# A change to a kernel

A Trainium2 kernel in Tile. Each change is traced through the code before it is run; then its result is given, and at the end why.

## The inputs

From the reference program:

~~~python
D_MODEL = 1024
BATCH = 1
SEQ = 512
DEPTH = 1
PLE_DIM = 256
N_HEADS = 8
HEAD_DIM = 64
N_KV_HEADS = 2
HEADS_PER_GROUP = N_HEADS // N_KV_HEADS
L_CMP = 32
D_STRIDE = 16
CMP_HIDDEN = 256
L_SLC = 64
N_SEL = 16
WINDOW = 512
Q_BLOCK = 128
N_BUCKETS = 32
MAX_EXACT = N_BUCKETS // 2
MAX_DISTANCE = 128
D_CONV = D_MODEL // 2
CONV_WIDTH = 31
D_FF = 2816
FFN_CONV_WIDTH = 3
EPS = 1e-6
NEG = -1e30
FORCE = 1e4
N_CONV_IN = 2 * D_CONV
N_Q = N_HEADS * HEAD_DIM
N_KV = 6 * N_KV_HEADS * HEAD_DIM
N_NSA_GATE = 3 * N_HEADS
N_MERGE = 2 * D_MODEL
N_IN = N_CONV_IN + N_Q + N_KV + N_NSA_GATE + N_MERGE
kernel_name = "hybrid_conformer_nsa_gated_block"
_first_inputs = setup_inputs
_narrow_inputs = setup_inputs
~~~

The reference program's inputs, by name, type and shape:

~~~text
x: float32 [1, 512, 1024]
p: float32 [1, 1, 512, 256]
rel_bias: float32 [32, 8]
norm_mix: float32 [1, 1024]
w_in: float32 [1, 1024, 4376]
conv_dw_w: float32 [1, 31, 512]
conv_dw_b: float32 [1, 512]
conv_ln_g: float32 [1, 512]
conv_ln_b: float32 [1, 512]
w_conv_out: float32 [1, 512, 1024]
cmp_pe_k: float32 [1, 32, 64]
cmp_pe_v: float32 [1, 32, 64]
w_ck1: float32 [1, 2048, 256]
w_ck2: float32 [1, 256, 64]
w_cv1: float32 [1, 2048, 256]
w_cv2: float32 [1, 256, 64]
w_attn_out: float32 [1, 512, 1024]
w_out: float32 [1, 1024, 1024]
norm_ffn: float32 [1, 1024]
w_up: float32 [1, 1024, 5632]
ffn_dw_w: float32 [1, 3, 5632]
ffn_dw_b: float32 [1, 5632]
w_down: float32 [1, 2816, 1024]
norm_ple: float32 [1, 1024]
w_ple_gate: float32 [1, 1024, 1024]
w_ple: float32 [1, 256, 1024]
norm_final: float32 [1024]
~~~

## The kernel

This version passes the check below. Parts that the changes do not touch are left out, as marked.

~~~python
import math
from contextlib import ExitStack
import numpy as np
import concourse.bass as bass
import concourse.tile as tile
from concourse import mybir
from concourse._compat import with_exitstack
F32 = mybir.dt.float32
F32R = mybir.dt.float32r
AF = mybir.ActivationFunctionType
ALU = mybir.AluOpType
AX = mybir.AxisListType
P = 128
S = 512
D = 1024
NT = S // P
KC = D // P
NH = 8
DH = 64
NG = 2
HPG = 4
NCMP = 31
L_CMP = 32
D_CONV = 512
CONV_W = 31
D_FF = 2816
NF = D_FF // P
PLE = 256
EPS = 1e-6
BIG = 1e30
ACT_SCALED = ((2,), (0,), (0, 1), (0, 1, 2))
N_BEFORE = 21
LATE = 2
PARTS = 2
X_AT = 6
CMP_AT = 9
Z_NAMES = "01cv2kKA3BCD"
SCORE_AT = {1: ((0, 1, 2, 3),), 2: ((0, 1), (2, 3)), 3: ((0, 1), (2,), (3,)), 4: ((0, 1), (2,), (3,), ())}
SCALE_AT = {1: ((0, 1, 2, 3),), 2: ((0, 1, 2, 3), ()), 3: ((0, 1), (2, 3), ()), 4: ((0, 2), (1, 3), (), ())}
CAT_WAIT = 1
TAPS_Z = (0.63, 0.63, 0.63, 0.63, 0.63, 0.63, 0.63, 0.63, 0.63, 0.63, 0.63, 0.71, 0.63, 0.63, 0.63, 0.63, 0.72, 0.72, 0.64, 0.7, 0.7, 0.7, 0.7, 0.7)
TAIL = (0, 0.41, 0.03, 0.41, 0.72, 0.86, 0.86, 0.72, 0.34, 0.36, 1.24, 0.86, 1.0, 0.86, 0.86, 0.86, 0.86, 0.86)
FILL = (2.0, 2.08, 2.08, 2.08, 2.08, 1.76, 1.8, 2.08, 1.29, 2.42, 2.42, 2.42, 2.42, 2.05, 2.09, 2.29, 1.86, 2.09)
N_STEPS = (1, 2, 3, 4)
ORDER = [(t, g, b) for t in (3, 2, 1, 0) for g in range(NG) for b in range(2)]
TAPS = (0.53, 0.94, 0.94, 0.94, 0.94, 0.9, 0.9, 0.9, 0.9, 2.1, 1.57, 2.63, 2.1, 0.7, 0.7, 0.7, 0.7, 0.74)
WARM = 3
WJ = 528
VL = 656
C_U = 0
C_Q = 1024
C_KV = 1536
C_NG = 2304
C_MG = 2328
def _t5_bucket(n):
    n = np.maximum(n, 0)
    nf = np.maximum(n, 16).astype(np.float32)
    large = 16 + (np.log(nf / np.float32(16)) / np.float32(math.log(8.0)) * np.float32(16)).astype(np.int32)
    return np.where(n < 16, n, np.minimum(large, 31))
def _constants():
    i = np.arange(VL)
    dist = 511 - i
    neg_onehot = np.zeros((33, VL), np.float32)
    bucket = np.where(dist >= 0, _t5_bucket(dist), 32)
    neg_onehot[bucket, i] = -1.0
    ident = np.eye(P, dtype=np.float32)
    cmask = (np.arange(P)[:, None] >= 16 * np.arange(8)[None, :] + 31).astype(np.float32)
    return neg_onehot, np.ascontiguousarray(np.concatenate([ident, cmask], axis=1))
@with_exitstack
def block_kernel(ctx: ExitStack, tc: tile.TileContext, x, p, rel_bias, norm_mix, w_in, conv_dw_w, conv_dw_b,
                 conv_ln_g, conv_ln_b, w_conv_out, cmp_pe_k, cmp_pe_v, w_ck1, w_ck2, w_cv1, w_cv2,
                 w_attn_out, w_out, norm_ffn, w_up, ffn_dw_w, ffn_dw_b, w_down, norm_ple, w_ple_gate,
                 w_ple, norm_final, neg_onehot, consts_in, out):
    nc = tc.nc
    pool = lambda name, bufs, **kw: ctx.enter_context(tc.tile_pool(name=name, bufs=bufs, **kw))
    cst = pool("cst", 1)
    sb = pool("sb", 1)
    psum = pool("psum", 1, space=bass.MemoryType.PSUM)
    dram = pool("dram", 1, space=bass.MemoryType.DRAM)
    PHASE_TAGS = (("A", "B", "VV", "W", "accX", "aT", "oT"),
                  ("x2", "hf", "ppT", "ple", "tt", "second", "gain"))
    phases = [tc.tile_pool(name=name, bufs=1, reuse_waits="tile") for name in ("mixers", "channels")]
    phase = [phases[0].__enter__(), None]
    def next_phase():
        phases[0].__exit__(None, None, None)
        phase[:] = None, ctx.enter_context(phases[1])
    ctx.enter_context(tc.manual_schedule())
    def ps(shape=(P, 512)):
        return psum.tile(list(shape), F32, name="ps", tag="ps", bufs=8)
    def work(name, shape, dtype=F32, tag=None, bufs=1):
        tag = tag or name
        home = next((p_ for p_, tags in zip(phase, PHASE_TAGS) if tag in tags), sb)
        return home.tile(list(shape), dtype, name=name, tag=tag, bufs=bufs)
    def f32(ap):
        return ap.bitcast(F32)
    def hi_of(dst, src, scale=1.0):
        nc.scalar.activation(dst, src, AF.Copy, scale=scale)
    def lo_of(dst, src, hi, engine=nc.vector):
        engine.tensor_tensor(dst, src, f32(hi), op=ALU.subtract)
    def cols(w, k0, nk, c0, n):
        return w[k0 * P:(k0 + nk) * P, c0:c0 + n].rearrange("(k p) n -> p k n", p=P)
    def mm_w(o, hl, j, cs, a_hi, a_lo, start, stop):
        nc.tensor.matmul(o, hl[:, 0, j, cs], a_hi, start=start, stop=False)
        nc.tensor.matmul(o, hl[:, 0, j, cs], a_lo, start=False, stop=False)
        nc.tensor.matmul(o, hl[:, 1, j, cs], a_hi, start=False, stop=stop)
    def mm_block(o, hl, j0, a, start):
        for k in range(4):
            nc.tensor.matmul(o, hl[:, 0, j0 + k, :], a[:, 0, k, :], start=start and k == 0, stop=False, skip_group_check=True)
            nc.tensor.matmul(o, hl[:, 0, j0 + k, :], a[:, 1, k, :], start=False, stop=False, skip_group_check=True)
            nc.tensor.matmul(o, hl[:, 1, j0 + k, :], a[:, 0, k, :], start=False, stop=k == 3, skip_group_check=True)
    def mm_a(o, a_hi, a_lo, w_hi, w_lo, start, stop):
        nc.tensor.matmul(o, a_hi, w_hi, start=start, stop=False)
        nc.tensor.matmul(o, a_hi, w_lo, start=False, stop=False)
        nc.tensor.matmul(o, a_lo, w_hi, start=False, stop=stop)
    pieces = []
    def z_piece(c0):
        pieces.append((("z", c0), [cols(w_in, 0, KC, c0, P)], KC, P, "whl"))
    def cmp_piece(kv, q):
        pieces.append((("cmp", kv, q), [cols((w_ck1, w_cv1)[kv], 4 * q, 4, 0, 256)], 4, 256, None))
    ple = {}
    def rows_pieces(name, w, ks):
        for n in range(2):
            for i in range(0, len(ks), 2):
                nk = len(ks[i:i + 2])
                pieces.append(((name, n, ks[i]), [cols(w, ks[i], nk, 512 * n, 512)], nk, 512, "whl"))
    def ple_piece(n):
        pieces.append((("ple", n), [cols(w_ple, 0, 2, 512 * n, 512)], 2, 512, "whl"))
    def glu_pieces(c):
        return [C_U + D_CONV + c * P, C_U + c * P]
    by_name = {"c": [C_KV], "v": [C_KV + P], "k": [C_KV + 2 * P], "K": [C_KV + 4 * P]}
    by_name.update({str(c): glu_pieces(c) for c in range(4)})
    by_name.update({"ABCD"[c]: [C_Q + c * P] for c in range(4)})
    Z_ORDER = [c0 for name in Z_NAMES for c0 in by_name[name]] + [C_MG + m * P for m in range(16)]
    CMP_AFTER = CMP_AT
    for i, c0 in enumerate(Z_ORDER):
        z_piece(c0)
        if CMP_AFTER <= i < CMP_AFTER + 8:
            cmp_piece((i - CMP_AFTER) // 4, (i - CMP_AFTER) % 4)
    MIX_ORDER = tuple((name, m2) for name in ("co", "ao") for m2 in range(4))
    for name, m2 in MIX_ORDER:
        w = w_conv_out if name == "co" else w_attn_out
        pieces.append(((name, m2), [cols(w, 0, 4, 256 * m2, 256)], 4, 256, "whl"))
    rows_pieces("out", w_out, list(range(KC)))
    def up_raw(f):
        pieces.append((("11raw", f), [cols(w_up, 0, KC, f * P, P)], KC, P, "first"))
        pieces.append((("22raw", f), [cols(w_up, 0, KC, (NF + f) * P, P)], KC, P, "second"))
    def up_sums(*names):
        for name, f in names:
            pieces.append(((name, f), None, 4 if name == "22" else KC, P, "add" if name in ("a", "b") else "sum"))
    FFN_GROUPS = ((0, 8), (8, 16), (16, NF))
    for f0, f1 in FFN_GROUPS:
        for f in range(f0, f1):
            if f == 0:
                up_raw(0)
                up_sums(("a", 0), ("b", 0))
                up_raw(1)
                up_sums(("a", 1))
                ple_piece(0)
                up_sums(("11", 0), ("11", 1), ("t12", 0), ("t12", 1), ("b", 1), ("t34", 0), ("22", 0))
                continue
            if f + 1 < NF:
                up_raw(f + 1)
                up_sums(("a", f + 1), ("b", f + 1), ("11", f + 1))
            up_sums(("t34", f))
            if f + 1 < NF:
                up_sums(("t12", f + 1))
            up_sums(("22", f))
        rows_pieces("down%d" % f0, w_down, list(range(f0, f1)))
    ple_piece(1)
    rows_pieces("gate", w_ple_gate, list(range(KC)))
    CUT = 4
    class Stream:
        limit, parts = CUT, 1
        adds = 2
        dmas = cuts = taken = raws = wholes = seconds = hls = call = 0
        def __init__(self):
            self.raw, self.hl, self.asked, self.stages = {}, {}, {}, []
            self.block, self.sums = {}, {}
        def pump(self, force=False):
            while self.stages:
                self.work()
            while self.cuts < self.dmas and (force or self.asked[self.cuts] < self.call):
                i = self.cuts
                key, _, a, b, tag = pieces[i]
                if tag in ("first", "second"):
                    self.blocks(key[1], self.raw[i], tag)
                elif tag == "add":
                    if self.stages or not self.adds:
                        break
                    self.adds -= 1
                    self.add(*key)
                elif tag == "sum":
                    src, at = self.sums[key]
                    if self.hls >= self.limit or self.call < at:
                        break
                    hl = work("whl", (P, 2, a, b), F32R, tag="whl", bufs=CUT)
                    self.hl[i] = hl
                    self.cut(hl, src, a, nc.gpsimd if key[0] == "22" else nc.vector)
                    self.hls += 1
                    self.seconds -= key[0] == "22"
                    self.raws -= key[0] == "11"
# ... lines 202 to 209 left out
                self.cuts += 1
            while self.dmas < len(pieces):
                i = self.dmas
                key, srcs, a, b, tag = pieces[i]
                if tag in ("sum", "add"):
                    self.asked[i] = self.call
                    self.dmas += 1
                    continue
                if key == ("ple", 0):
                    ple[0] = work("ple", (P, NT, 512))
                    raw = ple[0][:, 2:4, :]
                else:
# ... lines 222 to 242 left out
        def blocks(self, f, raw, tag):
            for name, j in zip(("11", "21") if tag == "first" else ("12", "22"), (0, 4)):
                self.block[name, f] = raw[:, j:j + 4]
            if tag == "first":
                self.sums["11", f] = raw, self.call
            else:
                self.sums["22", f] = raw[:, 4:8], self.call
        def add(self, name, f):
            to = work("tt", (P, KC, P), tag="tt", bufs=3)
            at = lambda name: self.block[name, f]
            sub = lambda to, x_, y_: nc.gpsimd.tensor_tensor(to, x_, y_, op=ALU.subtract)
            if name == "a":
                t1, t2 = to[:, 0:4], to[:, 4:8]
                self.block["t2", f] = t2
                sub(t1, at("12"), at("11"))
                sub(t2, at("22"), t1)
                self.sums["t12", f] = to, self.call + 1
            else:
                sub(to[:, 4:8], at("21"), at("t2"))
                sub(to[:, 0:4], at("22"), at("12"))
                self.sums["t34", f] = to, self.call + 1
        def cut(self, hl, raw, a, engine=nc.vector):
            n = self.parts
            ks = [slice(a * j // n, a * (j + 1) // n) for j in range(n)]
            for j in range(n + 1):
                def stage(j=j):
                    if j < n:
                        hi_of(hl[:, 0, ks[j]], raw[:, ks[j]])
                    if j:
                        lo_of(hl[:, 1, ks[j - 1]], raw[:, ks[j - 1]], hl[:, 0, ks[j - 1]], engine)
                self.stages.append(stage)
            self.work()
        def work(self):
            if self.stages:
                self.stages.pop(0)()
        def take(self, *key):
            while pieces[self.taken][4] in ("first", "second", "add"):
                self.taken += 1
            i = self.taken
            assert pieces[i][0] == key, (pieces[i][0], key)
            if i >= self.cuts - 2:
                while self.stages:
                    self.work()
            self.taken += 1
            for _ in range(9):
                if self.cuts <= i:
                    self.pump(force=True)
                    while self.stages:
                        self.work()
            return self.hl[i] if pieces[i][4] is not None else self.raw[i]
        def done(self):
            self.hls -= 1
        def done_raw(self):
            self.wholes -= 1
    st = Stream()
    x_rows = x.rearrange("(t p) d -> t p d", p=P)
    xt = []
    def load_x(t):
        xt.append(work("xin", (P, D), tag="act", bufs=8))
        nc.sync.dma_start(xt[t], x_rows[t])
    def load_gain(g):
        gb = work("gain", (P, D), tag="gain") if phase[1] else work("gain", (P, D), tag="oT", bufs=2)
        nc.sync.dma_start(gb, bass.AP(tensor=g.tensor, offset=g.offset, ap=[[0, P], [1, D]]))
        return gb[:, 0:512], gb[:, 512:D]
    VNG = ((0, 3), (3, 3), (6, 2))
    vraw = work("vraw", (P, KC, 280), tag="B", bufs=2)
    def load_vng(k0, nk):
        nc.sync.dma_start(vraw[:, k0:k0 + nk, 0:P], cols(w_in, k0, nk, C_KV + 3 * P, P))
        nc.sync.dma_start(vraw[:, k0:k0 + nk, P:280], cols(w_in, k0, nk, C_KV + 5 * P, P + 24))
    grow = work("grow", (1, D), tag="act", bufs=8)
    nc.sync.dma_start(grow, norm_mix.unsqueeze(0))
    load_x(0)
    ci = cst.tile([P, P + 8], F32, name="ci")
# ... lines 316 to 323 left out
    load_x(3)
    st.pump()
    sg = cst.tile([P, NT, 3 * NH], F32, name="sg")
    mhalf = cst.tile([P, 1], F32, name="mhalf")
    nc.gpsimd.memset(mhalf, -0.5)
    ones = work("ones", (1, P), tag="sc", bufs=2)
    nc.gpsimd.memset(ones, 1.0)
    gain = [ps(), ps()]
    for n in range(2):
        nc.tensor.matmul(gain[n], ones, grow[:, n * 512:(n + 1) * 512], start=True, stop=True)
    warm = ps()
    for _ in range(WARM):
        nc.tensor.matmul(warm[:, :P], ones, grow[:, 0:P], start=True, stop=True)
    nc.scalar.activation(sg[:, 0, 0:1], mhalf, AF.Sigmoid)
    class Norm:
        def __init__(self, row, gain):
            self.row, self.gain = row, gain
            self.ss = work("ss", (P, 3), tag="ss", bufs=8)
        def half(self, n):
            return self.row[:, n * 512:(n + 1) * 512]
        def square_sum(self, i, n):
            junk = work("junk", (P, 512), tag="tmp", bufs=3)
            nc.scalar.activation(junk, self.half(n), AF.Square, scale=D ** -0.5, accum_out=self.ss[:, i:i + 1])
        def first(self):
            self.square_sum(0, 0)
            nc.gpsimd.tensor_scalar(self.ss[:, 1:2], self.ss[:, 0:1], EPS, None, op0=ALU.add)
        def second(self):
            self.square_sum(2, 1)
            self.finish()
        def finish(self):
            ss = self.ss
            self.rs = work("rstd", (P, 1), tag="rstd", bufs=4)
            nc.gpsimd.tensor_tensor(self.rs, ss[:, 2:3], ss[:, 1:2], op=ALU.add)
            nc.gpsimd.tensor_tensor(self.rs, self.rs, mhalf, op=ALU.pow)
        def rows(self, halves=False):
            if halves:
                self.h = [work("hhalf", (P, 512), tag="S", bufs=8) for _ in range(2)]
            else:
                h = work("hrow", (P, 2, 512), tag="pT", bufs=2)
                self.h = [h[:, n] for n in range(2)]
            for n in range(2):
                nc.vector.scalar_tensor_tensor(self.h[n], self.half(n), self.rs, self.gain[n],
                                               op0=ALU.mult, op1=ALU.mult)
        def to_T(self, hT, t):
            for n in range(2):
                pt = ps((P, 4, P))
                for k in range(4):
                    nc.tensor.transpose(pt[:, k, :], self.h[n][:, k * P:(k + 1) * P], ident)
                ks, ts = slice(4 * n, 4 * n + 4), slice(t * P, (t + 1) * P)
                hi_of(hT[:, 0, ks, ts], pt)
                lo_of(hT[:, 1, ks, ts], pt, hT[:, 0, ks, ts])
    def vec_rows(name, parts):
        R = sum(a.shape[0] for a in parts)
# ... lines 377 to 381 left out
        v = cst.tile([P, R], F32, name=name)
        def turn():
            pt = ps((P, P))
            nc.tensor.transpose(pt[:, :R], nat[:R, :], ident[:R, :R])
            nc.vector.tensor_copy(v, pt[:, :R])
# ... lines 387 to 389 left out
    VV = work("VV", (P, NT, 2 * NG, 2, DH), F32R, tag="VV")
    vng_w, vng_o = [], {}
    def vng_cut(i, engine):
        k0, nk = VNG[i]
        hl = work("vhl", (P, 2, nk, 280), F32R, tag="whl", bufs=CUT)
        hi_of(hl[:, 0], vraw[:, k0:k0 + nk])
        engine.tensor_tensor(hl[:, 1], vraw[:, k0:k0 + nk], f32(hl[:, 0]), op=ALU.subtract)
        vng_w.append(hl)
        st.hls += 1
# ... lines 399 to 414 left out
    norms = [Norm(xt[t], gain) for t in range(NT)]
    def norm_in(t):
        norms[t].first()
        norms[t].second()
        norms[t].rows()
    rel = cst.tile([33, NH], F32, name="rel")
# ... lines 421 to 462 left out
    half_gb = cst.tile([P, 8], F32, name="half_gb")
# ... lines 464 to 467 left out
    W = work("W", (P, NH, WJ), tag="W")
    vdram = dram.tile([16, NH, VL], F32, name="vdram")
    def bias_table():
        vrow = work("vrow", (NH, VL), tag="act", bufs=8)
        for c0, c1 in ((0, 512), (512, VL)):
            pv = ps()
            nc.tensor.matmul(pv[:NH, :c1 - c0], rel, oh[:, c0:c1], start=True, stop=True)
            nc.scalar.activation(vrow[:, c0:c1], pv[:NH, :c1 - c0], AF.Copy)
        return vrow
    def bias_store(vrow):
        nc.sync.dma_start(vdram.rearrange("c h i -> h c i"), vrow.unsqueeze(1).to_broadcast([NH, 16, VL]))
    def bias_load():
        for a in range(0, P, 16):
            nc.sync.dma_start(W[a:a + 16], bass.AP(tensor=vdram.tensor, offset=vdram.offset + 127 - a,
                                                   ap=[[NH * VL - 1, 16], [VL, NH], [1, WJ]]))
            yield
    def z_chunk(c0, evac):
        st.pump()
        hl = st.take("z", c0)
        o = ps()
        for k in range(KC):
            mm_w(o, hl, k, slice(0, P), hT[:, 0, k, :], hT[:, 1, k, :], k == 0, k == KC - 1)
            if k % 2 == 1:
                st.work()
            yield
        st.done()
        evac(o)
    KQ = work("KQ", (P, 2, 2, NG, S), F32R, tag="B", bufs=2)
    QQ = work("QQ", (P, NH, S), F32R, tag="B", bufs=2)
    def k_evac(b, o):
        halves = (slice(0, DH), slice(DH, P))
        for g in range(NG):
            hi_of(KQ[halves[0], b, 0, g, :], o[halves[g], :])
        for g in range(NG):
            lo_of(KQ[halves[0], b, 1, g, :], o[halves[g], :], KQ[halves[0], b, 0, g, :])
        for part in range(2):
            for g in range(NG):
                hi_of(KQ[halves[1], b, part, g, :], f32(KQ[halves[0], b, part, g, :]))
    def q_evac(c, o):
        halves = (slice(0, DH), slice(DH, P))
        for r in range(2):
            hi_of(QQ[halves[0], 2 * c + r, :], o[halves[r], :], -0.125)
        for r in range(2):
            nc.vector.scalar_tensor_tensor(QQ[halves[1], 2 * c + r, :], o[halves[r], :], -0.125,
                                           f32(QQ[halves[0], 2 * c + r, :]), op0=ALU.mult, op1=ALU.subtract)
    KCt = cst.tile([P, 2, NG, 32], F32R, name="KCt")
    VC = cst.tile([32, NG, 2, DH], F32R, name="VC")
    nc.gpsimd.memset(f32(KCt), 0.0)
    nc.gpsimd.memset(f32(VC), 0.0)
    peT = cst.tile([P, 2, L_CMP], F32, name="peT")
    w2k = cst.tile([P, 2, 2, DH], F32, name="w2k")
    w2v = cst.tile([P, 2, DH], F32, name="w2v")
    def load_pe():
        pe_nat = work("pe_nat", (L_CMP, 2, NG, DH), tag="sc", bufs=2)
        for g in range(NG):
            nc.sync.dma_start(pe_nat[:, 0, g, :], cmp_pe_k)
            nc.sync.dma_start(pe_nat[:, 1, g, :], cmp_pe_v)
        return pe_nat
    def turn_pe(pe_nat):
        pe_ps = ps((P, 2, L_CMP))
        for kv in range(2):
            nc.tensor.transpose(pe_ps[:, kv, :], pe_nat[:, kv].rearrange("l g d -> l (g d)"), ident[:L_CMP, :L_CMP])
        nc.vector.tensor_copy(peT, pe_ps)
    def load_w2():
        for a in range(2):
            nc.sync.dma_start(w2k[:, :, a, :], w_ck2.rearrange("(k p) d -> p k d", p=P))
        nc.sync.dma_start(w2v, w_cv2.rearrange("(k p) d -> p k d", p=P))
    kpe, Xw = {}, {}
    def kpe_evac(kv, o):
        for ab in range(2):
            kp = work("kpe", (P, 512), tag="S", bufs=8)
            pe = peT[:, kv, 16 * ab:16 * ab + 16]
            nc.vector.tensor_tensor(kp.rearrange("p (c l) -> p c l", l=16), o.rearrange("p (c l) -> p c l", l=16),
                                    pe.unsqueeze(1).to_broadcast([P, 32, 16]), op=ALU.add)
            kpe[kv, ab] = kp
    def cmp_x(kv):
        Xw[kv] = []
        for ab in range(2):
            xa = work("X", (P, NG, S), tag="act", bufs=8)
            for g in range(NG):
                for r in range(2):
                    nc.sync.dma_start(xa[r * DH:(r + 1) * DH, g, 0:S - r], kpe[kv, ab][g * DH:(g + 1) * DH, r:S])
            Xw[kv].append(xa)
# ... lines 551 to 565 left out
    def cmp_hidden(kv):
        hid[kv] = work("hid", (P, 2, 2 * NCMP), tag="sc", bufs=2)
        for hf in range(2):
            nc.scalar.activation(hid[kv][:, hf, :], hid_ps[kv][hf].rearrange("p g c -> p (g c)"), AF.Gelu_apprx_tanh)
    def cmp_k():
        o = ps((P, NG, NCMP))
        for hf in range(2):
            nc.tensor.matmul(o.rearrange("p g c -> p (g c)"), w2k[:, hf].rearrange("p a d -> p (a d)"),
                             hid[0][:, hf, :], start=hf == 0, stop=hf == 1)
        hi_of(KCt[:, 0, :, 0:NCMP], o)
        lo_of(KCt[:, 1, :, 0:NCMP], o, KCt[:, 0, :, 0:NCMP])
    def cmp_v():
        o = ps((NCMP, NG, DH))
        for g in range(NG):
            for hf in range(2):
                nc.tensor.matmul(o[:, g, :], hid[1][:, hf, g * NCMP:(g + 1) * NCMP], w2v[:, hf, :],
                                 start=hf == 0, stop=hf == 1)
        hi_of(VC[0:NCMP, :, 0, :], o)
        lo_of(VC[0:NCMP, :, 1, :], o, VC[0:NCMP, :, 0, :])
# ... lines 585 to 587 left out
    def gate_evac(c, o):
        s2[c] = work("s2", (P, 512), tag="tmp", bufs=3)
        nc.scalar.activation(s2[c], o, AF.Sigmoid)
    def conv_evac(c, o):
        while c >= 3 and len(conv_left(c - 3)):
            next(conv_pace.gen)
        a = work("aT", (P, CONV_W - 1 + S), tag="aT", bufs=3)
        nc.gpsimd.memset(a[:, :CONV_W - 1], 0.0)
        nc.vector.tensor_tensor(a[:, CONV_W - 1:], o, s2[c], op=ALU.mult)
        k = CONV_W - 1
        nc.scalar.activation(acc[:, c, :], a[:, k:k + S], AF.Identity, scale=convw[:, 4 * k + c:4 * k + c + 1],
                             bias=convv[:, c:c + 1])
        chains.append([(c, a, k) for k in range(CONV_W - 1)])
# ... lines 601 to 657 left out
    def conv_left(c):
        return [1 for chain in chains for x_ in chain if x_[0] == c]
    mg = {}
    def mg_evac(m, o):
        if m % 2 == 0:
            mg[m // 2] = work("mg", (P, 2, 512), tag="act", bufs=8)
        nc.scalar.activation(mg[m // 2][:, m % 2, :], o, AF.Tanh, scale=0.5)
# ... lines 665 to 667 left out
    def part_hi(pt, n):
        n_pT[0] += 1
        if n_pT[0] % 3 == 0 and LATE == 2:
            a = work("pT", (P, 2, 512), F32R, tag="whl", bufs=CUT)
        else:
            a = work("pT", (P, 2, 512), F32R, tag="pT", bufs=2)
        hi_of(a[:n, 0, :], pt[:n])
        return a, lambda: lo_of(a[:n, 1, :], pt[:n], a[:n, 0, :])
    def pv_mm(po, v, a, n, start, stop):
        nc.tensor.matmul(po, v, a[:n, 0, :], start=start, stop=False)
        nc.tensor.matmul(po, v, a[:n, 1, :], start=False, stop=stop)
# ... lines 679 to 693 left out
    def cmp_probs(t):
        n = 8 * t + 8
        sc = sc_of[t]
        r = work("cr", (P, NH), tag="cr", bufs=2)
        nc.vector.tensor_reduce(r, sc[:, :, :n], axis=AX.X, op=ALU.add)
        nc.vector.reciprocal(r, r)
        nc.vector.tensor_tensor(r, r, sg[:, t, 0:3 * NH:3], op=ALU.mult)
        if t == 0:
            nc.vector.tensor_tensor(sc[:, :, :n], sc[:, :, :n], cmask.unsqueeze(1).to_broadcast([P, NH, n]), op=ALU.mult)
        nc.vector.tensor_tensor(sc[:, :, :n], sc[:, :, :n], r.unsqueeze(2).to_broadcast([P, NH, n]), op=ALU.mult)
# ... lines 704 to 731 left out
        def expo(self, j):
            nc.scalar.activation(self.S[j], self.S[j], AF.Exp, scale=-1.0, bias=self.m[:, j:j + 1],
                                 accum_out=self.sum[:, j:j + 1])
        def ratio(self):
            self.r = work("ar", (P, HPG), tag="ar", bufs=4)
            s0 = self.g * HPG * 3 + 1 + self.b
            nc.vector.reciprocal(self.r, self.sum)
            nc.vector.tensor_tensor(self.r, self.r, sg[:, self.t, s0:s0 + 3 * HPG - 2:3], op=ALU.mult)
        def scale(self, j):
            if j in ACT_SCALED[self.t]:
                nc.scalar.activation(self.S[j], self.S[j], AF.Copy, scale=self.r[:, j:j + 1])
            else:
                nc.vector.tensor_scalar(self.S[j], self.S[j], self.r[:, j:j + 1], None, op0=ALU.mult)
        def turned(self, k):
            pt = ps()
            for j in range(HPG):
                nc.tensor.transpose(pt[:, j * P:(j + 1) * P], self.S[j][:, k * P:(k + 1) * P], ident)
            if k == self.t and not self.use_act:
                s_live[0] -= self.n_s
            return part_hi(pt, P)
        def pv(self, k, a):
            key = self.t, self.g
            first = key not in po_of
            if first:
                po_of[key] = ps()
            pv_mm(po_of[key], VV[:, k, self.b * NG + self.g].rearrange("p a d -> p (a d)"), a, P, first, False)
    s_live = [0]
    def cmp_turned(t, g):
        n = 8 * t + 8
        pt = ps()
        for j in range(HPG):
            nc.tensor.transpose(pt[:n, j * P:(j + 1) * P], sc_of[t][:, g * HPG + j, :n], ident)
        return part_hi(pt, n)
    def cmp_pv(t, g, a):
        n = 8 * t + 8
        pv_mm(po_of[t, g], VC[:n, g].rearrange("p a d -> p (a d)"), a, n, False, True)
    def o_evac(t, g):
        po = po_of[t, g]
        ts = slice(t * P, (t + 1) * P)
        tmp = work("otmp", (DH, 512), tag="tmp", bufs=3)
        nc.scalar.activation(tmp, po[DH:P, :], AF.Copy)
        for r in range(2):
            a = po[0:DH, :].rearrange("p (j q) -> p j q", q=P)[:, r::2, :]
            b_ = tmp.rearrange("p (j q) -> p j q", q=P)[:, r::2, :]
            nc.vector.tensor_tensor(oT[g][r * DH:(r + 1) * DH, :, ts], a, b_, op=ALU.add)
    def attention(order):
        units = [None] * len(order)
        cmp_seen, late = {}, []
        def step(place, fn=None):
            late.append(fn)
            yield place
            if len(late) > LATE:
                f = late.pop(0)
                if f:
                    f()
        def ahead(i):
            if i < len(order):
                units[i] = Unit(*order[i])
                t = order[i][0]
                if t not in cmp_seen:
                    cmp_seen[t] = i
                    cmp_scores(t)
        def close(i):
            if i < len(order):
                units[i].ratio()
                if cmp_seen[order[i][0]] == i:
                    cmp_probs(order[i][0])
# ... lines 799 to 840 left out
                def fn(t=t, g=g, a=a):
                    cmp_pv(t, g, a)
                    o_evac(t, g)
# ... lines 844 to 846 left out
    class Pace:
        def __init__(self, gen, rate):
            self.gen, self.rate, self.credit, self.live = gen, rate, 0.0, True
        def __call__(self, n=1.0):
            self.credit += self.rate * n
            while self.live and self.credit >= 1:
                self.credit -= 1
                try:
                    next(self.gen)
                except StopIteration:
                    self.live = False
        def drain(self):
            while self.live:
                self.credit = 1
                self.rate = 0
                self()
    conv_pace = Pace(conv_steps(), 1.0)
    def run(gen):
        for _ in gen:
            conv_pace()
    def evac_of(c0):
        if c0 < D_CONV:
            return lambda o: conv_evac(c0 // P, o)
        if c0 < C_Q:
            return lambda o: gate_evac((c0 - D_CONV) // P, o)
        if c0 < C_KV:
            return lambda o: q_evac((c0 - C_Q) // P, o)
        if c0 < C_KV + 2 * P:
            return lambda o: kpe_evac((c0 - C_KV) // P, o)
        if c0 < C_NG:
            return lambda o: k_evac((c0 - C_KV - 2 * P) // (2 * P), o)
        return lambda o: mg_evac((c0 - C_MG) // P, o)
    vrow = bias_table()
    st.parts = PARTS
# ... lines 881 to 915 left out
    def part_conv():
        for c in range(4):
            hi_of(cat[:, 0, 0, c, :], acc[:, c, :])
            lo_of(cat[:, 0, 1, c, :], acc[:, c, :], cat[:, 0, 0, c, :])
    def mixer_out(name, kind, m2, done):
        st.pump()
        hl = st.take(name, m2)
# ... lines 923 to 932 left out
    def conv_done_(m, o):
        g_ = mg[m // 2][:, m % 2, :]
        nc.vector.scalar_tensor_tensor(g_, g_, 1.0, o, op0=ALU.add, op1=ALU.mult)
    def fill_steps():
        nonlocal cat
        for c0 in Z_ORDER[N_BEFORE:]:
            yield from z_chunk(c0, evac_of(c0))
        conv_pace.drain()
        tail_pace.drain()
        cat = work("cat", (P, 2, 2, 4, S), F32R, tag="A")
        part_conv()
        for _ in range(CAT_WAIT):
            yield
        for m2 in range(4):
            yield from mixer_out("co", 0, m2, conv_done_)
# ... lines 948 to 952 left out
    st.limit = CUT - 1 if LATE == 2 else CUT
# ... lines 954 to 961 left out
    st.limit, st.parts = CUT, 1
# ... lines 963 to 967 left out
    def attn_done(m, o):
        ysum[m] = work("t1", (P, 512), tag="S", bufs=8)
        nc.vector.scalar_tensor_tensor(ysum[m], mg[4 + m // 2][:, m % 2, :], 1.0, o, op0=ALU.add, op1=ALU.mult)
        nc.vector.tensor_tensor(ysum[m], ysum[m], mg[m // 2][:, m % 2, :], op=ALU.add)
    prows = []
    def load_p(tt):
        pr = work("prow", (P, 2, PLE), tag="tmp", bufs=3)
        nc.sync.dma_start(pr, p[2 * tt * P:2 * (tt + 1) * P, :].rearrange("(t p) e -> p t e", p=P))
        prows.append(pr)
    def p_parts(t):
        pt = ps((P, 2, P))
        for k in range(2):
            nc.tensor.transpose(pt[:, k, :], prows[t // 2][:, t % 2, k * P:(k + 1) * P], ident)
        ts = slice(t * P, (t + 1) * P)
        hi_of(ppT[:, 0, :, ts], pt)
        lo_of(ppT[:, 1, :, ts], pt, ppT[:, 0, :, ts])
# ... lines 984 to 986 left out
    for m2 in range(4):
        for _ in mixer_out("ao", 1, m2, attn_done):
            pass
        for m in (2 * m2, 2 * m2 + 1):
            yT[m] = work("y", (P, 2, 512), F32R, tag="act", bufs=8)
            hi_of(yT[m][:, 0], ysum[m], 0.5)
            nc.vector.scalar_tensor_tensor(yT[m][:, 1], ysum[m], 0.5, f32(yT[m][:, 0]), op0=ALU.mult, op1=ALU.subtract)
    next_phase()
    x2 = work("x2", (P, NT, D))
    ppT = work("ppT", (P, 2, 2, S), F32R)
    def rows_product(name, ks, a_of, done, late=None, filler=None, between=None, last=None, banks=None, order=range(NT),
                     cut_on=False):
        for n in range(2):
            o = [banks(n, t) if banks else ps() for t in range(NT)]
            def part(t, kk, hl):
                for j, k in enumerate(kk):
                    a_hi, a_lo = a_of(k, t)
                    mm_a(o[t], a_hi, a_lo, hl[:, 0, j, :], hl[:, 1, j, :], k == ks[0], k == ks[-1])
            hls = []
            for i in range(0, len(ks), 2):
                kk = ks[i:i + 2]
                st.pump()
                hl = st.take(name, n, ks[i])
                hls.append((kk, hl))
                if n == 0 or late is None:
                    for t in range(NT):
                        part(t, kk, hl)
                        st.work()
                    st.done()
            if n == 0 or late is None:
                for t in range(NT):
                    done(t, n, o[t])
                continue
            if between:
                between()
            before = None
            for t in order:
                if t == NT - 1 and last:
                    last(hls, o[t])
                    break
                for i, (kk, hl) in enumerate(hls):
                    part(t, kk, hl)
                    st.work()
                    if t == NT - 1:
                        st.done()
                        if i < 2:
                            st.pump()
                    if cut_on and i == 2 and before is not None:
                        late(before)
                done(t, n, o[t])
                if cut_on:
                    st.pump()
                elif before is not None:
                    late(before)
                before = t
            if filler:
                filler()
            if not last and not cut_on:
                late(NT - 1)
    def ple_half(n):
        hl = st.take("ple", n)
        if n:
            ple[n] = work("ple", (P, NT, 512), tag="hf", bufs=7)
        for t in range(NT):
            ts = slice(t * P, (t + 1) * P)
            o = ps()
            for k in range(2):
                mm_a(o, ppT[:, 0, k, ts], ppT[:, 1, k, ts], hl[:, 0, k, :], hl[:, 1, k, :], k == 0, k == 1)
            nc.scalar.activation(ple[n][:, t, :], o, AF.Copy, scale=0.5)
        st.done()
    def residual(t, n, o, gain):
        xs = x2[:, t, n * 512:(n + 1) * 512]
        nc.vector.tensor_tensor(xs, o, xs, op=ALU.add)
        if gain is None:
            return
        if n == 0:
            norms[t] = Norm(x2[:, t, :], gain)
            norms[t].first()
        else:
            norms[t].second()
            if gain is not gain_f:
                norms[t].rows()
    hf, hsum = {}, {}
    ROWS_FIRST, EVERY = ("s1", "s2"), ("s1", "s2", "s3", "s4", "a22")
    def row_sums(t):
        if t < 2:
            return
        a11, a12, a21, a22 = *norms[t - 2].h, *norms[t].h
        s12, s34 = [work("hsum", (P, 2, 512), tag="pT", bufs=2) for _ in range(2)]
        s1, s2, s3, s4 = s12[:, 0], s12[:, 1], s34[:, 0], s34[:, 1]
        hsum[t] = s1, s2, s3, s4
        nc.vector.tensor_tensor(s1, a21, a22, op=ALU.add)
        nc.vector.tensor_tensor(s2, s1, a11, op=ALU.subtract)
        nc.gpsimd.tensor_tensor(s3, a11, a21, op=ALU.subtract)
        nc.gpsimd.tensor_tensor(s4, a12, s2, op=ALU.subtract)
    def turn_halves(t, names):
        src_of = dict(zip(EVERY, (*hsum[t], norms[t].h[1]))) if t >= 2 else \
            dict(zip(("a11", "a12"), norms[t].h))
        for name in names if t >= 2 else ("a11", "a12"):
            src = src_of[name]
            if name not in hf:
                hf[name] = work("hf", (P, 2, 4, 256), F32R, tag="hf", bufs=7)
            pt = ps((P, 4, P))
            for k in range(4):
                nc.tensor.transpose(pt[:, k, :], src[:, k * P:(k + 1) * P], ident)
            ts = slice(t % 2 * P, t % 2 * P + P)
            hi_of(hf[name][:, 0, :, ts], pt)
            lo_of(hf[name][:, 1, :, ts], pt, hf[name][:, 0, :, ts])
    def fw(k, c):
        return ffnw[k // 2][:, (k % 2) * 44 + c:(k % 2) * 44 + c + 1]
    gates, values = [ps(), ps()], [ps(), ps()]
    LO, HI = slice(0, 256), slice(256, 512)
    act, first = {}, {}
    class Pair:
        def __init__(self, f):
            self.f, self.gate, self.value, self.extra = f, gates[f % 2], values[f % 2], ps()
        def m1(self):
            self.b1 = st.take("11", self.f)
            mm_block(self.extra[:, HI], self.b1, 0, hf["a11"], True)
            nc.scalar.activation(self.value[:, HI], self.extra[:, HI], AF.Copy)
        def seed_gate(self):
            nc.scalar.activation(self.gate[:, LO], self.value[:, HI], AF.Copy)
        def m5(self):
            self.t12 = st.take("t12", self.f)
            mm_block(self.extra[:, LO], self.t12, 0, hf["s1"], True)
            self.e = work("m5", (P, 256), tag="sc", bufs=2)
            nc.scalar.activation(self.e, self.extra[:, LO], AF.Copy)
        def m6(self):
            mm_block(self.value[:, HI], self.t12, 4, hf["s2"], False)
            st.done()
            nc.scalar.activation(self.value[:, LO], self.value[:, HI], AF.Copy)
        def m2(self):
            mm_block(self.gate[:, LO], self.b1, 4, hf["a12"], False)
            st.done()
        def m7(self):
            self.t34 = st.take("t34", self.f)
            mm_block(self.value[:, HI], self.t34, 0, hf["s3"], False)
            nc.scalar.activation(self.gate[:, HI], self.value[:, HI], AF.Copy)
        def m3(self):
            b22 = st.take("22", self.f)
            mm_block(self.value[:, LO], b22, 0, hf["s4"], False)
            st.done()
        def m4(self):
            mm_block(self.gate[:, HI], self.t34, 4, hf["a22"], False)
            st.done()
        def taps(self, u, o, c):
            for k in (1, 0):
                d = 2 - k
                nc.vector.scalar_tensor_tensor(u[:, d:], o[:, :S - d], fw(k, c), u[:, d:], op0=ALU.mult, op1=ALU.add)
        def after(self):
            f, c = self.f, NF + self.f
            uv, ug, v = [work(name, (P, 512), tag="S", bufs=8) for name in ("uv", "ug", "v")]
            halves = lambda a: a.rearrange("p (h t) -> p h t", h=2)
            nc.vector.tensor_tensor(halves(v), halves(self.value), self.e.unsqueeze(1).broadcast_to((P, 2, 256)),
                                    op=ALU.add)
            yield
            yield
            yield
            nc.scalar.activation(ug, self.gate, AF.Identity, scale=fw(2, f), bias=fw(3, f))
            yield
            nc.scalar.activation(uv, v, AF.Identity, scale=fw(2, c), bias=fw(3, c))
            self.taps(ug, self.gate, f)
            yield
            nc.scalar.activation(ug, ug, AF.Gelu_apprx_tanh)
            self.taps(uv, v, c)
            yield
            nc.vector.tensor_tensor(uv, ug, uv, op=ALU.mult)
            yield
            a = act[f] = work("a", (P, 2, 512), F32R, tag="act", bufs=8)
            hi_of(a[:, 0], uv)
            yield
            yield
            lo_of(a[:, 1], uv, a[:, 0])
    gain_f = load_gain(norm_ffn)
    for t in range(NT):
        p_parts(t)
    for t in range(NT):
        nc.sync.dma_start(x2[:, t, :], x_rows[t])
    pairs = {}
    def ready(t):
        norms[t].rows(halves=True)
        row_sums(t)
    def out_done(t, n, o):
        residual(t, n, o, gain_f)
        if n and t != 3:
            ready(t)
        if n and t == 1:
            st.adds = 1
    def out_late(t):
        turn_halves(t, ROWS_FIRST if t == 2 else EVERY)
        if t == 1:
            turn_halves(2, ("s3", "s4", "a22"))
    def before_last():
        ready(3)
        st.adds = len(pieces)
        st.pump()
        ple_half(0)
        st.work()
        st.pump()
        pairs[0] = Pair(0)
        pairs[0].m1()
        st.work()
        st.pump()
        turn_halves(3, ("s1",))
        pairs[0].seed_gate()
        pairs[1] = Pair(1)
        pairs[1].m1()
        st.work()
        st.pump()
        turn_halves(3, ("s2",))
        pairs[1].seed_gate()
        pairs[1].m2()
        st.work()
        st.pump()
    rows_product("out", list(range(KC)),
                 lambda k, t: (yT[k][:, 0, t * P:(t + 1) * P], yT[k][:, 1, t * P:(t + 1) * P]),
                 out_done, out_late, before_last,
                 banks=lambda n, t: (gates + values)[t] if n else ps(), order=(0, 2, 1, 3), cut_on=True)
    tails = []
    def step():
        for tail in list(tails):
            if next(tail, tails) is tails:
                tails.remove(tail)
    def slot(product, cut=True):
        product()
        st.work()
        step()
        if cut:
            st.pump()
    gain_p = None
    for f0, f1 in FFN_GROUPS:
        for f in range(f0, f1):
            this, coming = pairs[f], pairs.get(f + 1)
            if f == 0:
                slot(this.m5)
                turn_halves(3, ("s3",))
                slot(this.m6)
                turn_halves(3, ("s4",))
                slot(coming.m5)
                turn_halves(3, ("a22",))
                slot(this.m7)
                slot(this.m2)
            else:
                slot(this.m6)
                if f > 1:
                    slot(this.m2)
                else:
                    step()
                if f + 1 < NF:
                    coming = pairs[f + 1] = Pair(f + 1)
                    slot(coming.m1)
                slot(this.m7)
                if f + 1 < NF:
                    slot(coming.m5)
                    coming.seed_gate()
            tails.append(this.after())
            slot(this.m3)
            slot(this.m4)
        while tails:
            step()
        last = f1 == NF
        if last:
            gain_p = load_gain(norm_ple)
            hpT = [work("hpT", (P, 2, KC, P), F32R, tag="hf", bufs=7) for t in range(NT)]
        ks = list(range(f0, f1))
        rows_product("down%d" % f0, ks, lambda k, t: (act[k][:, 0, t * P:(t + 1) * P], act[k][:, 1, t * P:(t + 1) * P]),
                     lambda t, n, o: residual(t, n, o, gain_p if last else None),
                     (lambda t: norms[t].to_T(hpT[t], 0)) if last else None, (lambda: ple_half(1)) if last else None,
                     banks=None if last else lambda n, t: ps() if t < 3 else gates[(f1 - 1) % 2])
    gain_o = load_gain(norm_final)
    out_rows = out.rearrange("(t p) d -> t p d", p=P)
    sig = {}
    def gate(t, c0, c1, o):
        s_ = work("pg", (P, 512), tag="S", bufs=8)[:, :c1 - c0]
        nc.scalar.activation(s_, o, AF.Tanh, scale=0.5)
        nc.vector.scalar_tensor_tensor(s_, s_, 1.0, ple[c0 // 512][:, t, c0 % 512:c0 % 512 + c1 - c0], op0=ALU.add, op1=ALU.mult)
        nc.vector.tensor_tensor(x2[:, t, c0:c1], x2[:, t, c0:c1], s_, op=ALU.add)
    def gate_done(t, n, o):
        gate(t, n * 512, n * 512 + 512, o)
        if n == 0:
            norms[t] = Norm(x2[:, t, :], gain_o)
        else:
            norms[t].square_sum(2, 1)
            finish(t)
    def finish(t):
        norms[t].finish()
        nc.vector.tensor_tensor(x2[:, t, 512:], x2[:, t, 512:], gain_o[1], op=ALU.mult)
        nc.scalar.activation(x2[:, t, 0:512], x2[:, t, 0:512], AF.Copy, scale=norms[t].rs)
        nc.vector.tensor_scalar(x2[:, t, 512:], x2[:, t, 512:], norms[t].rs, None, op0=ALU.mult)
        nc.sync.dma_start(out_rows[t, :, 512:], x2[:, t, 512:])
        nc.sync.dma_start(out_rows[t, :, 0:512], x2[:, t, 0:512])
    def gate_last(hls, o):
        t = NT - 1
        ss = norms[t].ss
        for h in range(2):
            oh_ = o[:, 0:256] if h == 0 else ps((P, 256))
            for kk, hl in hls:
                for j, k in enumerate(kk):
                    ts, cs = slice(t * P, (t + 1) * P), slice(256 * h, 256 * h + 256)
                    mm_a(oh_, hpT[t][:, 0, k, :], hpT[t][:, 1, k, :], hl[:, 0, j, cs], hl[:, 1, j, cs], k == 0, k == KC - 1)
            c0 = 512 + 256 * h
            gate(t, c0, c0 + 256, oh_)
        for h in range(2):
            c0 = 512 + 256 * h
# ... lines 1291 to 1295 left out
    def gate_first():
        for t in range(NT):
            norms[t].first()
            nc.vector.tensor_tensor(x2[:, t, 0:512], x2[:, t, 0:512], gain_o[0], op=ALU.mult)
    rows_product("gate", list(range(KC)),
                 lambda k, t: (hpT[t][:, 0, k, :], hpT[t][:, 1, k, :]), gate_done,
                 lambda t: None, None, gate_first, gate_last)
_INS = ["x", "p", "rel_bias", "norm_mix", "w_in", "conv_dw_w", "conv_dw_b", "conv_ln_g", "conv_ln_b", "w_conv_out",
        "cmp_pe_k", "cmp_pe_v", "w_ck1", "w_ck2", "w_cv1", "w_cv2", "w_attn_out", "w_out", "norm_ffn", "w_up",
        "ffn_dw_w", "ffn_dw_b", "w_down", "norm_ple", "w_ple_gate", "w_ple", "norm_final"]
_LAYERED = set(_INS) - {"x", "p", "rel_bias", "norm_final"}
def kernel(**inputs):
# ... lines 1308 to 1319 left out
    for name, a in arrays.items():
        args[name[3:]] = nc.dram_tensor(name, a.shape, mybir.dt.from_np(a.dtype), kind="ExternalInput").ap()
    args["out"] = nc.dram_tensor("out_0", (S, D), F32, kind="ExternalOutput").ap()
# ... lines 1323 to 1327 left out
~~~

## The check

Each version is built for the chip and then run in the instruction-level simulator with its race detector on. The run must end, and the outputs must be finite and agree with the reference within bounds. A version can fail by a data race, a semaphore race, a deadlock, NaN or inf, wrong values, a read of memory that it has not written, or a refusal by the build. The simulator fills memory that was never written with NaN and refuses most reads of bytes that still belong to an earlier tile. Tile gives a tile its slot at its first write; tiles of one tag take their slots in the order in which the code first writes them, while other ready work may be reordered; a deadlock over slots is found when the kernel is built.

## Change 1, to the kernel above

~~~diff
--- before.py
+++ after.py
@@ -148,24 +148,25 @@
         for name, f in names:
             pieces.append(((name, f), None, 4 if name == "22" else KC, P, "add" if name in ("a", "b") else "sum"))
     FFN_GROUPS = ((0, 8), (8, 16), (16, NF))
-    for f0, f1 in FFN_GROUPS:
-        for f in range(f0, f1):
-            if f == 0:
-                up_raw(0)
-                up_sums(("a", 0), ("b", 0))
-                up_raw(1)
-                up_sums(("a", 1))
-                ple_piece(0)
-                up_sums(("11", 0), ("11", 1), ("t12", 0), ("t12", 1), ("b", 1), ("t34", 0), ("22", 0))
-                continue
-            if f + 1 < NF:
-                up_raw(f + 1)
-                up_sums(("a", f + 1), ("b", f + 1), ("11", f + 1))
-            up_sums(("t34", f))
-            if f + 1 < NF:
-                up_sums(("t12", f + 1))
-            up_sums(("22", f))
-        rows_pieces("down%d" % f0, w_down, list(range(f0, f1)))
+    DOWN_IN = {f1 + 1: (f0, f1) for f0, f1 in FFN_GROUPS if f1 < NF}
+    up_raw(0)
+    up_sums(("a", 0), ("b", 0))
+    up_raw(1)
+    up_sums(("a", 1))
+    ple_piece(0)
+    up_sums(("11", 0), ("11", 1), ("t12", 0), ("t12", 1), ("b", 1), ("t34", 0), ("22", 0))
+    for f in range(1, NF):
+        if f + 1 < NF:
+            up_raw(f + 1)
+            up_sums(("a", f + 1), ("b", f + 1), ("11", f + 1))
+        if f in DOWN_IN:
+            f0, f1 = DOWN_IN[f]
+            rows_pieces("down%d" % f0, w_down, list(range(f0, f1)))
+        up_sums(("t34", f))
+        if f + 1 < NF:
+            up_sums(("t12", f + 1))
+        up_sums(("22", f))
+    rows_pieces("down%d" % FFN_GROUPS[-1][0], w_down, list(range(*FFN_GROUPS[-1])))
     ple_piece(1)
     rows_pieces("gate", w_ple_gate, list(range(KC)))
     CUT = 4
@@ -1156,6 +1157,7 @@
             hi_of(a[:, 0], uv)
             yield
             yield
+            yield
             lo_of(a[:, 1], uv, a[:, 0])
     gain_f = load_gain(norm_ffn)
     for t in range(NT):
@@ -1195,9 +1197,6 @@
         st.pump()
         turn_halves(3, ("s2",))
         pairs[1].seed_gate()
-        pairs[1].m2()
-        st.work()
-        st.pump()
     rows_product("out", list(range(KC)),
                  lambda k, t: (yT[k][:, 0, t * P:(t + 1) * P], yT[k][:, 1, t * P:(t + 1) * P]),
                  out_done, out_late, before_last,
@@ -1213,46 +1212,48 @@
         step()
         if cut:
             st.pump()
-    gain_p = None
-    for f0, f1 in FFN_GROUPS:
-        for f in range(f0, f1):
-            this, coming = pairs[f], pairs.get(f + 1)
-            if f == 0:
-                slot(this.m5)
-                turn_halves(3, ("s3",))
-                slot(this.m6)
-                turn_halves(3, ("s4",))
-                slot(coming.m5)
-                turn_halves(3, ("a22",))
-                slot(this.m7)
+    def down(f0, f1, gain, *late, **kw):
+        rows_product("down%d" % f0, list(range(f0, f1)),
+                     lambda k, t: (act[k][:, 0, t * P:(t + 1) * P], act[k][:, 1, t * P:(t + 1) * P]),
+                     lambda t, n, o: residual(t, n, o, gain), *late, **kw)
+    def drain():
+        while tails:
+            step()
+    for f in range(NF):
+        this, coming = pairs[f], pairs.get(f + 1)
+        if f == 0:
+            slot(this.m5)
+            turn_halves(3, ("s3",))
+            slot(coming.m2)
+            slot(this.m6)
+            turn_halves(3, ("s4",))
+            slot(coming.m5)
+            turn_halves(3, ("a22",))
+            slot(this.m7)
+            slot(this.m2)
+        else:
+            slot(this.m6)
+            if f > 1:
                 slot(this.m2)
             else:
-                slot(this.m6)
-                if f > 1:
-                    slot(this.m2)
-                else:
-                    step()
-                if f + 1 < NF:
-                    coming = pairs[f + 1] = Pair(f + 1)
-                    slot(coming.m1)
-                slot(this.m7)
-                if f + 1 < NF:
-                    slot(coming.m5)
-                    coming.seed_gate()
-            tails.append(this.after())
-            slot(this.m3)
-            slot(this.m4)
-        while tails:
-            step()
-        last = f1 == NF
-        if last:
-            gain_p = load_gain(norm_ple)
-            hpT = [work("hpT", (P, 2, KC, P), F32R, tag="hf", bufs=7) for t in range(NT)]
-        ks = list(range(f0, f1))
-        rows_product("down%d" % f0, ks, lambda k, t: (act[k][:, 0, t * P:(t + 1) * P], act[k][:, 1, t * P:(t + 1) * P]),
-                     lambda t, n, o: residual(t, n, o, gain_p if last else None),
-                     (lambda t: norms[t].to_T(hpT[t], 0)) if last else None, (lambda: ple_half(1)) if last else None,
-                     banks=None if last else lambda n, t: ps() if t < 3 else gates[(f1 - 1) % 2])
+                step()
+            if f + 1 < NF:
+                coming = pairs[f + 1] = Pair(f + 1)
+                slot(coming.m1)
+            if f in DOWN_IN:
+                drain()
+                down(*DOWN_IN[f], None, banks=lambda n, t: ps() if t < 3 else coming.gate)
+            slot(this.m7)
+            if f + 1 < NF:
+                slot(coming.m5)
+                coming.seed_gate()
+        tails.append(this.after())
+        slot(this.m3)
+        slot(this.m4)
+    drain()
+    gain_p = load_gain(norm_ple)
+    hpT = [work("hpT", (P, 2, KC, P), F32R, tag="hf", bufs=7) for t in range(NT)]
+    down(*FFN_GROUPS[-1], gain_p, lambda t: norms[t].to_T(hpT[t], 0), lambda: ple_half(1))
     gain_o = load_gain(norm_final)
     out_rows = out.rearrange("(t p) d -> t p d", p=P)
     sig = {}
~~~

### Trace

**Step 1. The hunks.**
(a) Piece list: the loop over `FFN_GROUPS` becomes one loop `for f in range(1, NF)`. `DOWN_IN = {f1 + 1: (f0, f1) ...}` puts the down pieces of the first two groups after `("11", f + 1)` and before `("t34", f)`. This touches the order of raw loads and of the `whl` tiles.
(b) `after()`: one more `yield` between `hi_of(a[:, 0], uv)` and `lo_of(a[:, 1], ...)`. It touches tags `act` and `S`.
(c) `before_last`: `pairs[1].m2()` with its `st.work()` and `st.pump()` is removed.
(d) Main loop: `slot(coming.m2)` enters at f = 0. `down(...)` moves inside the loop at `f in DOWN_IN`, after a `drain()`, with bank `coming.gate` for t = 3. The last group is drained and computed after the loop. It touches tags `act`, `ps`, `whl` and the gate banks.

**Step 2. Hunk (a), order of takes.** With groups (0, 8), (8, 16), (16, 22), `DOWN_IN` is {9: (0, 8), 17: (8, 16)}. Does each `take` meet its key? At f = 9 the pieces run 11(10), down0 (two halves of four), t34(9), t12(10), 22(9). The main loop at f = 9 runs `m6` and `m2` (no new take), `coming.m1` taking 11(10), `down(0, 8)`, `m7` taking t34(9), `coming.m5` taking t12(10), `m3` taking 22(9). At f = 17 the same holds with 18. At f = 21 no new pair comes: t34(21), 22(21), then down16, ple 1, gate. The assertion `pieces[i][0] == key` holds.

**Step 3. Hunks (c) and (d), moved m2.** Does pair 1 still get m2 exactly once? The removed call was in `before_last`; the new one is `slot(coming.m2)` at f = 0, and at f = 1 the `else: step()` branch skips it. `seed_gate` of pair 1 is still issued in `before_last`, so the seed in `gate[:, LO]` comes before the accumulating block. The operand `hf["a12"]` was made by `turn_halves` for t < 2 earlier. For `whl`, b1 of pairs 0 and 1 are both held while t12(0) is taken: three, and t12(1) makes four, equal to `CUT`. `coming.m2` then calls `st.done()`. `take("t12", 0)` starts with two held, so it is not blocked. This place closes.

**Step 4. Gate bank in the middle down.** At f = 9 `coming` is pair 10, whose gate is `gates[0]`. Does it hold anything live? Pair 8 used it, and its last readers are the `ug` activation and `taps(ug, self.gate, f)` in tail 8, which `drain()` issues before the down. Pair 10's `m1` writes only `extra[:, HI]` and `value[:, HI]`; `seed_gate` comes after the down. The down's matmuls set the has_written bits of all 512 columns of that bank, so the later copied seed is accumulated on, as the Trainium skill's page on PSUM says of engine-written data where the bit is set. Tag `ps` has 8: two gates, two values, extra(10), and three for t < 3. Extra(9) had its last access in `m5` during f = 8, so it can be replaced. Eight fit.

**Step 5. Tag `act`, when its tiles are written.** `act[f] = work("a", (P, 2, 512), F32R, tag="act", bufs=8)` is first written by `hi_of(a[:, 0], uv)`. `act` is in neither list of `PHASE_TAGS`, so it lives in `sb` with eight slots. Which `next` of a tail reaches it? Yields: after `v` (1), two bare ones (2, 3), after `ug` (4), `uv` and taps (5), gelu (6), product (7), then the eighth `next` writes `act[f]`. With the added yield, `lo_of` comes on the eleventh.

**Step 6. Tag `act`, by hand.** Tails 0 to 7 write `act[0]` to `act[7]`: eight tiles, after the `y` tiles whose readers finished with the out product. Tail 8 is appended at f = 8 after `m7`, `m5` and `seed_gate`. `slot(m3)` and `slot(m4)` are its first and second `next`. At f = 9, `m6` is the third, `m2` the fourth, `coming.m1` the fifth. Then `if f in DOWN_IN: drain()` runs the sixth to the eleventh, because `drain` loops until `tails` is empty. The eighth writes `act[8]`, ahead of `down(0, 8, None, ...)`.

Does a slot exist? `act[0]` to `act[7]` are all still to be read: the only readers are the lambda in `down`, `act[k][:, 0, t * P:...]` for k in 0..7. `act[8]` is the ninth live tile in eight slots. Before the change, the drain at the end of group 0 held only tails up to 7, and `act[8]` followed the down. The key `f1 + 1` lets one more tail into the drain.

**Step 7. Can the write simply wait?** `act[8]`'s `hi_of` is a ScalarE activation that needs `act[0]`'s slot, free only after the last matmul of down0 that reads it, in half n = 1 with key `("down0", 1, 0)`. Could that matmul run while ScalarE waits? Its weights come from `cut`, whose first part is `hi_of(hl[:, 0, ...])`, also on ScalarE. At most `CUT` = 4 `whl` tiles exist and 11(10), held by `b1` until `m2` at f = 10, takes one. So at most three of down0's eight pieces can be cut before the drain; the n = 1 pieces start at the fifth. Their `hi_of` comes behind the blocked activation in the ScalarE stream. The kernel enters `tc.manual_schedule()`, and ScalarE is a strict FIFO by the Trainium skill's TensorE page. VectorE adds a second link: `lo_of(a[:, 1], uv, a[:, 0])` of tail 8 is ahead of `residual` and of the pieces' `lo_of`. The circle is: `act[8]` write, down0 n = 1 matmul, its weight cut, `act[8]` write.

Could reordering break it? Only if the scheduler moved down0's scalar and vector work, as far as the piece `("down0", 1, 0)` needs it, ahead of the `act[8]` write; a manual schedule gives no ground for that, though this is the residual doubt.

**Step 8. Remaining places.** At f = 17 the same occurs: `act[16]` is written while `act[8]` to `act[15]` await down8. The last group holds six tiles and would be fine. The yield in (b) delays only the low part; `uv` then keeps its `S` slot one step longer, a small matter beside step 6. Parts of `pump` are left out and are not relied on beyond the limit of four `whl` tiles, which `bufs=CUT` fixes.

**Step 9. Weighing.** Takes, banks and the moved m2 close. The slot circle in tag `act` at f = 9 is met on the written order whatever the timing, and it needs no chance overlap. The forecast is that building stops on a deadlock over slots.

Verdict before the run: it deadlocks (chance of passing: 6 in 100).

### Result

The version deadlocked.

~~~text
DeadlockException: Deadlock detected!
Tile wraw_5101 (needed by I-5102, InstDMACopy from kernel.py::237) is waiting for a slot of tag 'wraw' (without tag= or offset=, a tile's tag is its name) of pool 'sb' (bufs=2); all of that tag's slots are held by wraw_5026, wraw_5045.
Tile a_5069 (needed by I-5070, InstActivation from kernel.py::97) is waiting for a slot of tag 'act' of pool 'sb' (bufs=8); all of that tag's slots are held by a_4089, a_4217, a_4345, a_4473, a_4601, a_4729, a_4857, a_4983.
If the tiles on a line above must be live at the same time, raise bufs= for their tag or give some of them another tag.
  line 1324, in kernel: with tile.TileContext(nc) as tc:
~~~

## Trying a fix

Steps 6 and 7 found it: `a_5069` is `act[8]`, written by I-5070; the eight held `a_` tiles are `act[0]` to `act[7]`. `wraw_5101`, wanted by I-5102, is stuck behind them. The `drain()` before `down` is at fault: tail 7 has already ended and tail 8 must pause.

~~~diff
--- before.py
+++ after.py
@@ -1242,5 +1242,4 @@
                 slot(coming.m1)
             if f in DOWN_IN:
-                drain()
                 down(*DOWN_IN[f], None, banks=lambda n, t: ps() if t < 3 else coming.gate)
             slot(this.m7)
~~~

At f = 9 tail 7 gets its eleventh `next` in `slot(this.m2)`, so `act[7]` is complete. Tail 8 has had five: its gate reads are issued, and `act[8]` follows `down` in `m3`. f = 17 counts alike. Bank `coming.gate` is therefore free, `ps` stays at eight, and tail 8 keeps only a few `S` tiles. The left-out limits on `wraw` and the second raw tiles remain the main risk. Chance of passing: 88 in 100.

The patched version passed the check.

The run confirms that removing the one `drain()` line, which serves both f = 9 and f = 17, passes the check; the patched version was not run on a chip. It cures the fault: `act[8]` is now written after `down`. It gives up finishing tail 8 before the product and adds no order. That `wraw_5101` is stuck behind the `act` tiles is a guess at left-out lines of `pump`. Hunks (b) and (c) were not tested alone.

## Why change 1 failed

A tag has `bufs` slots, and the first write of a further tile waits for one to be released; the rule is in the message and in the check's text. A wait whose release is ordered behind the waiting write cannot end. Before the change, the loop `while tails: step()` ran at the end of each group, with tails of that group only, so at most eight `act` tiles were live and the next tail began after the down.

On a chip. The build stops while the instructions are being ordered, so no program exists and nothing reaches a chip.

The trace in hindsight. The forecast was right, and by the true cause. Step 6 decided it, and its recount with step 5 holds: five `next` calls before `drain()`, the eighth writes, the eleventh ends. One detail of step 4 is false: `drain()` does not issue the last gate readers of tail 8, since the `ug` activation and `taps(ug, self.gate, f)` come on its fourth and fifth `next`, in the `m2` and `coming.m1` slots of f = 9. They precede the down even in the patched version, so the bank is free as step 4 concludes. Step 6 also leaves out that `lo_of` reads `a[:, 0]`, but tails 0 to 7 have ended before `drain()`, so its count stands. Step 7 rests partly on the left-out lines of `pump` and on an unprinted scheduler, and it did not name the `wraw` slots that the message lists. The result settles its stated doubt: reordering did not free the slot. The repeat at f = 17 in step 8 was not reached by itself; the count is the same, and the patched version passes both places.

To carry over. When a product that reads tiles of a tag is moved later, count the tiles of that tag that are first written before it and still await a use in it or after it, whether a drain or ordinary steps write them, and compare the count with `bufs`. A tile beyond `bufs` may wait for its slot, but not where the release of every slot depends on work that is ordered behind its own write.
